# A change to a kernel

A Trainium2 kernel in raw Bass. Each change is traced through the code before it is run; then its result is given, and at the end why.

## The inputs

From the reference program:

~~~python
D_MODEL = 2048
BATCH = 1
SEQ = 256
DEPTH = 1
PLE_DIM = 256
CHUNK = 128
SGU_GROUPS = 8
SGU_GROUP_DIM = 128
SGU_WIDTH = SGU_GROUPS * SGU_GROUP_DIM
SB_HEADS = 8
SB_HEAD_DIM = 128
SB_WIDTH = SB_HEADS * SB_HEAD_DIM
Q_BLOCK = 128
FFN_HIDDEN = ((8 * D_MODEL + 3 * 256 - 1) // (3 * 256)) * 256
EPS = 1e-6
IN_COLS = 2 * SGU_WIDTH + 3 * SB_WIDTH + 2 * D_MODEL
N_MEM = 256
D_MIX = D_MODEL
D_CONV = 3 * D_MIX // 8
D_POOL = 3 * D_MIX // 8
D_XATT = D_MIX // 4
CONV_HEAD_DIM = 128
CONV_HEADS = D_CONV // CONV_HEAD_DIM
CONV_WIDTH = 3
POOL_WINDOWS = (2, 4, 8, 16)
POOL_GROUPS = len(POOL_WINDOWS)
POOL_GROUP_DIM = D_POOL // POOL_GROUPS
XATT_HEADS = 4
XATT_HEAD_DIM = D_XATT // XATT_HEADS
D_FF = ((8 * D_MODEL // 3 + 255) // 256) * 256
FFN_CONV_WIDTH = 3
D_IN = 3 * D_CONV + D_POOL + D_XATT
_drawn_inputs = setup_inputs
def setup_inputs(seed=0):
    out = dict(first_inputs(seed))
    for name, value in second_inputs(seed + 1).items():
        if name != "x":
            out[name + "_2"] = value
    return out
def setup_inputs(seed=0):
    import zlib
    import numpy as np
    out = dict(_drawn_inputs(seed))
    spreads = {}
    factors = {'sgu_norm_g': 4.246,
     'q_norm_g': 6.023,
     'k_norm_g': 6.213,
     'ple_norm_g': 6.022,
     'g_mem_2': 8.0,
     'pool_scale_2': 8.798,
     'ffn_conv_b_2': 26.861,
     'g_ffn_2': 5.13}
    for name, (base, spread) in spreads.items():
        noise = np.random.default_rng([zlib.crc32(name.encode()), seed]).standard_normal(out[name].shape)
        drawn = base * np.exp(spread * noise) if base else spread * noise
        out[name] = __import__('jax').numpy.asarray(drawn.astype(out[name].dtype))
    for name, factor in factors.items():
        out[name] = (out[name] * factor).astype(out[name].dtype)
    return out
~~~

## The kernel

This version passes the check below. Parts that the changes do not touch are left out, as marked.

~~~python
from contextlib import ExitStack
import numpy as np
import concourse.bass as bass
from concourse import mybir
P = 128
T = 256
D = 2048
KD = D // P
FF = 5632
KF = FF // P
EPS = 1e-6
RAW = 6
RING = 4
# ... lines 14 to 18 left out
AX_X = mybir.AxisListType.X
GAINS = (
# ... lines 21 to 27 left out
NCONST = sum(n for _, n in GAINS)
POOL_TILES = ((0, 0), (0, 1), (1, 0), (1, 1), (1, 2), (2, 1), (2, 2))
MIX_ORDER = (12, 14, 0, 2, 6, 8, 10, 4)
class Queue:
# ... lines 32 to 36 left out
    def wait(self, tokens):
        for token in tokens:
            if token is None:
                continue
            if isinstance(token, list):
                self.wait(token)
                continue
            sem, value = token
            if self.waited.get(sem.name, 0) < value:
                self.waited[sem.name] = value
                self.ops.append(lambda e, s=sem, v=value: e.wait_ge(s, v))
    def do(self, fn, *tokens):
        self.wait(tokens)
        self.n += 1
        self.ops.append(lambda e: fn(e).then_inc(self.sem, 1))
        return (self.sem, self.n)
    def plain(self, fn, *tokens):
        self.wait(tokens)
        self.ops.append(fn)
# ... lines 56 to 58 left out
class Loads:
# ... lines 60 to 62 left out
    def load(self, sem, dst, src, *tokens):
        self.count[sem.name] = self.count.get(sem.name, 0) + 16
        self.queue.plain(lambda e: e.dma_start(dst, src).then_inc(sem, 16), *tokens)
        return (sem, self.count[sem.name])
# ... lines 67 to 71 left out
class Chunk:
    def __init__(self, kind, after):
        self.kind = kind
        self.after = after
        self.drained = []
        self.reads = 0
        self.last = None
def two_block_kernel(nc, t, out):
    with ExitStack() as ctx:
        def sem(name):
            return ctx.enter_context(nc.semaphore(name))
# ... lines 83 to 87 left out
        def view(name, shape, offset, dt=F32):
            return nc.alloc_sbuf_tensor_at(name, shape, dt, offset=offset)
        ps = ctx.enter_context(nc.psum_tensor("ps", [P, 8, 512], F32))
        o_raw = reserve(RAW * 4096)
        o_wh = reserve(RING * 4096)
        o_wl = reserve(RING * 4096)
        o_x = reserve(16384)
        o_a = reserve(32768)
        o_b = reserve(90112)
        o_c = reserve(2560)
        o_m = reserve(1536)
        o_r = reserve(3072)
        o_s = reserve(256)
        o_t = reserve(8192)
        assert NCONST * 4 <= 2560 and place[0] <= nc.sbuf_usable_end
        raw = view("raw", [P, RAW, G], o_raw)
# ... lines 104 to 110 stand in the diff
        part = view("part", [P, T], o_r + 2048)
        small = view("small", [P, 64], o_s)
        tmp = view("tmp", [P, 2048], o_t)
        TA = tmp[:, 0:1024]
        TB = tmp[:, 1024:2048]
        ones = mats[:, 0, :]
        upper = mats[:, 1, :]
        strict = mats[:, 2, :]
# ... lines 119 to 126 stand in the diff
        rinv = small[:, 30:32]
        def parts(name, off_hi, off_lo, n):
            return Parts(view(name + "_hi", [P, n, T], off_hi, FR), view(name + "_lo", [P, n, T], off_lo, FR), n)
        h1 = parts("h1", o_a, o_a + 16384, 16)
        x1g = parts("x1g", o_a, o_a + 16384, 16)
        x2g = parts("x2g", o_a, o_a + 16384, 16)
        mg = parts("mg", o_a, o_a + 16384, 16)
        x4g = parts("x4g", o_a, o_a + 16384, 16)
        K = 1024
        U = view("U", [P, 8, T], o_b)
# ... lines 137 to 143 stand in the diff
        yb = parts("yb", o_b + 48 * K, o_b + 56 * K, 8)
        QN = view("QN", [P, 8, T], o_b + 64 * K)
        KN = view("KN", [P, 8, T], o_b + 72 * K)
        VA = view("VA", [P, 2, 1024], o_b + 80 * K)
        act1 = parts("act1", o_b, o_b + 44 * K, KF)
        act2 = parts("act2", o_b, o_b + 44 * K, KF)
        x3g = parts("x3g", o_b, o_b + 16 * K, 16)
        MR = view("MR", [P, 16, T], o_b + 32 * K)
        mix = parts("mix", o_b + 32 * K, o_b + 48 * K, 16)
        PR = view("PR", [P, 2, T], o_b + 80 * K)
        pp = parts("pp", o_b + 82 * K, o_b + 84 * K, 2)
        Z1 = view("Z1", [P, 12, T], o_b + 64 * K)
        KX = view("KX", [P, 4, T], o_b + 76 * K)
        VX = view("VX", [P, 2, 512], o_b + 80 * K)
# ... lines 158 to 160 left out
        O = view("O", [P, 16, T], o_a)
        s_slot = [sem(f"s_slot{i}") for i in range(RAW)]
        s_in = [sem(f"s_in{i}") for i in range(4)]
        s_cst, s_mats, s_misc, s_late, s_mem, s_out = (sem(n) for n in ("s_cst", "s_mats", "s_misc", "s_late", "s_mem", "s_out"))
        sp = Queue(sem("s_sp"))
        pe = Queue(sem("s_pe"))
        act = Queue(sem("s_act"))
        dve = Queue(sem("s_dve"))
        gp = Queue(sem("s_gp"))
        loads = Loads(sp)
        def gain(name, i):
            return cst[:, COL[name] + i:COL[name] + i + 1]
        granules = []
        todo = {}
# ... lines 175 to 183 stand in the diff
            if after is not None:
                at(chunk.last + RING, lambda s=chunk.last + RING: after(s, chunk))
            return chunk
# ... lines 187 to 195 stand in the diff
                for b in range(2):
                    norm["sum"] = pe.do(lambda e, b=b: e.matmul(
# ... lines 198 to 222 stand in the diff
                for i, c in enumerate(range(4 * j, 4 * j + 4)):
# ... lines 224 to 229 stand in the diff
            def third():
                norm_add(j, got["part"], norm)
# ... lines 232 to 240 stand in the diff
        def drain_rows(chunk, dst, norm, free=None):
            tok = []
            for b in range(2):
                tok.append(dve.do(lambda e, b=b: e.tensor_tensor(
                    dst[:, 2 * b:2 * b + 2, :], banks(chunk)[b].rearrange("p (k t) -> p k t", k=2), row(norm, 2),
                    ALU.mult), chunk.done, norm["tok"], free))
            chunk.drained = list(tok)
            return tok
        def residual(gname, dest, norm, free, n):
            def after(s, chunk):
                tok = []
                for b in range(2):
                    xs = X[:, 4 * n + 2 * b:4 * n + 2 * b + 2, :].rearrange("p k t -> p (k t)")
                    tok.append(dve.do(lambda e, b=b, xs=xs: e.tensor_tensor(xs, banks(chunk)[b], xs, ALU.add),
                                      chunk.done))
                chunk.drained = list(tok)
                spread(s + 1, n, X, lambda: tok, gname, dest, free, norm)
            return after
        norm1 = {"r": R[:], "rt": RT, "before": None}
        norm2 = {"r": R[:], "before": None}
        norm3 = {"r": R[:], "before": None}
        norm4 = {"r": R[:], "before": None}
# ... lines 263 to 280 stand in the diff
            def after(s, chunk):
                sl = slice(512 * n, 512 * n + 512)
                tok = [act.do(lambda e, b=b: e.activation(VS[:, b, sl], banks(chunk)[b], ACT.Gelu_apprx_tanh,
                                                          scale=RT[:, b:b + 1]), chunk.done, norm1["tok"])
                       for b in range(2)]
# ... lines 286 to 301 stand in the diff
                            v, v, ss[:, 4 * b:4 * b + 4].unsqueeze(2).broadcast_to([P, 4, P]), ALU.mult), g["r"], tok)
                at(s + 1, a)
                at(s + 2, b)
                at(s + 3, c)
                at(s + 4, d)
            return after
        vs_tok = {}
        u_tok = {}
        def after_u(n):
            def after(s, chunk):
                tok = drain_rows(chunk, U[:, 4 * n:4 * n + 4, :], norm1)
                def a():
                    u = U[:, 4 * n:4 * n + 4, :]
                    u_tok[n] = act.do(lambda e: e.activation(u, u, ACT.Gelu_apprx_tanh), tok)
# ... lines 316 to 325 left out
        bank_free = {4: None, 5: None, 6: None, 7: None}
        def sgu_pair(step, q):
            bk = 6 + q % 2
            g = {}
            def a():
                for i in range(2):
                    for b in range(2):
                        gg = 2 * q + i
                        g["mm"] = pe.do(lambda e, i=i, b=b, gg=gg: e.matmul(
                            ps[:, bk, i * T + b * P:i * T + b * P + P], VS[:, b, gg * P:(gg + 1) * P], WS[:, gg, :],
                            start=True, stop=True), vs_tok[q // 2], got_mats["wsm"], norm1["v"], bank_free[bk])
            def b():
                g["y"] = []
                for i in range(2):
                    gg = 2 * q + i
                    m = TA[:, i * T:(i + 1) * T].rearrange("p (b t) -> p b t", b=2)
                    tok = dve.do(lambda e, i=i, gg=gg, m=m: e.scalar_tensor_tensor(
                        m, ps[:, bk, i * T:(i + 1) * T].rearrange("p (b t) -> p b t", b=2), gain("sgu", gg),
                        BS[:, gg, :].unsqueeze(1).broadcast_to([P, 2, P]), ALU.mult, ALU.add), g["mm"])
                    bank_free[bk] = tok
                    g["y"].append(dve.do(lambda e, i=i, gg=gg: e.tensor_tensor(U[:, gg, :], U[:, gg, :],
                                                                               TA[:, i * T:(i + 1) * T], ALU.mult),
                                         tok, u_tok[q // 2]))
            def c():
                g["hi"] = act.do(lambda e: e.copy(ya.hi[:, 2 * q:2 * q + 2, :], U[:, 2 * q:2 * q + 2, :]), g["y"])
            def d():
                tok = dve.do(lambda e: e.tensor_tensor(ya.lo[:, 2 * q:2 * q + 2, :], U[:, 2 * q:2 * q + 2, :],
                                                       ya.hi[:, 2 * q:2 * q + 2, :].bitcast(F32), ALU.subtract), g["hi"])
                ya.ready[2 * q] = ya.ready[2 * q + 1] = tok
            at(step, a)
            at(step + 1, b)
            at(step + 2, c)
            at(step + 3, d)
        def after_qk(dst, g_ap, n):
            def after(s, chunk):
                d4 = dst[:, 4 * n:4 * n + 4, :]
# ... lines 362 to 368 stand in the diff
                def b():
                    for i in range(2):
# ... lines 371 to 390 stand in the diff
        def after_va(n):
            def after(s, chunk):
                sl = slice(512 * n, 512 * n + 512)
                tok = [act.do(lambda e, b=b: e.activation(VA[:, b, sl], banks(chunk)[b], ACT.Copy,
                                                          scale=RT[:, b:b + 1]), chunk.done) for b in range(2)]
                chunk.drained = list(tok)
                va_tok.extend(tok)
            return after
        sg_tok = {}
        def after_gate(n):
            def after(s, chunk):
                dst = SG[:, 4 * n:4 * n + 4, :]
                tok = drain_rows(chunk, dst, norm1)
                def a():
                    sg_tok[n] = act.do(lambda e: e.activation(dst, dst, ACT.Sigmoid), tok)
# ... lines 406 to 420 left out
        attention_from = len(granules) + RING + 1
        for n in range(8):
            last_in = gemm_chunk(t["w_in"], "T", h1, pairs16, after_gate(n), 10 + n)
        LT = tmp[:, 0:384]
        def head(step, h):
# ... lines 426 to 428 left out
            z = ps[:, 4, 0:384]
            tail = ps[:, 5, 0:384]
            blocks = LM.rearrange("p (b c) -> p b c", b=3)[:, 0:3:2, :]
            mask2 = strict.unsqueeze(1).broadcast_to([P, 2, P])
            g = {}
            def f0():
                pe.do(lambda e: e.matmul(ps[:, 4, 0:256], KN[:, h, 0:P], QN[:, h, :], start=True, stop=True),
# ... lines 436 to 441 stand in the diff
            def f2():
                g["lb"] = dve.do(lambda e: e.scalar_tensor_tensor(LB, z, 0.0, LT, ALU.min, ALU.subtract),
                                 g["l"], g["z"], head_tok.get(("o", h - 2)))
                head_tok["lt"] = g["lb"]
                g["lm"] = dve.do(lambda e: e.tensor_tensor(LM, LB, z, ALU.subtract), g["lb"])
                bank_free[4] = g["lm"]
                g["lmm"] = dve.do(lambda e: e.tensor_tensor(blocks, blocks, mask2, ALU.mult), g["lm"])
            def f3():
                pe.do(lambda e: e.matmul(ps[:, 5, 0:256], upper, LM[:, 0:256], start=True, stop=True),
                      g["lmm"], bank_free[5])
                pe.do(lambda e: e.matmul(ps[:, 5, P:T], ones, LM[:, 256:384], start=False, stop=True,
                                         skip_group_check=True))
                g["t"] = pe.do(lambda e: e.matmul(ps[:, 5, 256:384], upper, LM[:, 256:384], start=True, stop=True))
            def f4():
                g["arg"] = dve.do(lambda e: e.tensor_tensor(LB, tail, LB, ALU.add), g["t"])
                bank_free[5] = g["arg"]
            def f5():
                g["w"] = act.do(lambda e: e.activation(LM, LB, ACT.Exp), g["arg"], g["t"])
            def f6():
                g["wm"] = dve.do(lambda e: e.tensor_tensor(blocks, blocks, mask2, ALU.mult), g["w"])
            def f7():
                pe.do(lambda e: e.matmul(ps[:, 6, 0:T], VA[:, 0, h * P:(h + 1) * P], LM[:, 0:256], start=True,
                                         stop=True), g["wm"], va_tok, bank_free[6])
                g["o"] = pe.do(lambda e: e.matmul(ps[:, 6, P:T], VA[:, 1, h * P:(h + 1) * P], LM[:, 256:384],
                                                  start=False, stop=True, skip_group_check=True))
                head_tok[("o", h)] = g["o"]
            def f8():
                hi = dve.do(lambda e: e.tensor_copy(yb.hi[:, h, :], ps[:, 6, 0:T]), g["o"])
# ... lines 470 to 480 stand in the diff
                for b in range(2):
                    v = SG[:, 4 * n + 2 * b:4 * n + 2 * b + 2, :].rearrange("p k t -> p (k t)")
                    tok.append(dve.do(lambda e, b=b, v=v: e.tensor_tensor(v, banks(chunk)[b], v, ALU.mult),
                                      chunk.done, sg_tok[n]))
                chunk.drained = list(tok)
                ua_tok[n] = tok
            return after
        ua_tok = {}
        def after_ub(n):
            def after(s, chunk):
                tok = []
                for b in range(2):
                    v = SG[:, 16 + 4 * n + 2 * b:16 + 4 * n + 2 * b + 2, :].rearrange("p k t -> p (k t)")
                    tok.append(dve.do(lambda e, b=b, v=v: e.tensor_tensor(TA[:, b * 512:(b + 1) * 512], banks(chunk)[b],
                                                                          v, ALU.mult),
                                      chunk.done, sg_tok[4 + n], head_tok[("o", 7)], head_tok["lt"]))
                chunk.drained = list(tok)
# ... lines 498 to 500 left out
                def a():
                    g["hi"] = act.do(lambda e: e.copy(merged.hi[:, 4 * n:4 * n + 4, :], ta), m)
                def b():
                    tk = dve.do(lambda e: e.tensor_tensor(merged.lo[:, 4 * n:4 * n + 4, :], ta,
                                                          merged.hi[:, 4 * n:4 * n + 4, :].bitcast(F32), ALU.subtract),
                                g["hi"])
                    for c in range(4 * n, 4 * n + 4):
                        merged.ready[c] = tk
# ... lines 509 to 517 left out
        def after_ffn1(n):
            def after(s, chunk):
                ta = TA.rearrange("p (k t) -> p k t", k=4)
                tok = drain_rows(chunk, ta, norm2, part_tok.get("ta"))
# ... lines 522 to 525 left out
                def a():
                    g["s"] = act.do(lambda e: e.activation(gt, gt, ACT.Silu), tok)
                def b():
                    g["m"] = dve.do(lambda e: e.tensor_tensor(gt, gt, up, ALU.mult), g["s"])
                def c():
                    g["hi"] = act.do(lambda e: e.copy(hi, gt), g["m"])
# ... lines 532 to 560 left out
        def after_pgate(n):
            def after(s, chunk):
                ta = TA.rearrange("p (k t) -> p k t", k=4)
                tok = drain_rows(chunk, ta, norm3, part_tok["ta"])
                def a():
                    gate_tok[n] = act.do(lambda e: e.activation(TA, TA, ACT.Sigmoid), tok)
                at(s + 1, a)
            return after
        def after_ple(n):
            def after(s, chunk):
                def a():
                    tok = [dve.do(lambda e, b=b: e.tensor_tensor(TA[:, b * 512:(b + 1) * 512], banks(chunk)[b],
# ... lines 573 to 578 stand in the diff
                    spread(s + 2, n, X, lambda: xt, "mix", x3g, lambda: out1.done, norm4)
                at(s + 1, a)
# ... lines 581 to 593 stand in the diff
            spread(mem_at + 3 * j, j, MR, lambda: got_mats["mr"], "mem", mg, lambda: last_pg.done, normm)
        kv_tok = {}
        def after_kx(s, chunk):
            kv_tok["k"] = drain_rows(chunk, KX, normm)
        def after_vx(s, chunk):
            kv_tok["v"] = [act.do(lambda e, b=b: e.activation(VX[:, b, :], banks(chunk)[b], ACT.Copy,
                                                              scale=RTM[:, b:b + 1]), chunk.done, normm["tok"])
                           for b in range(2)]
            chunk.drained = list(kv_tok["v"])
        gemm_chunk(t["w_kv"], "T", mg, pairs16, after_kx, 0)
        kv_last = gemm_chunk(t["w_kv"], "N", mg, pairs16, after_vx, 1)
        x_at = kv_last.last + RING + 1
        SC = float(P) ** -0.5
        xt_tok = {}
        def xhead(step, h):
# ... lines 609 to 611 left out
            def f0():
# ... lines 613 to 616 left out
            def f1():
# ... lines 618 to 626 left out
            def f2():
# ... lines 628 to 632 left out
            def f3():
                for m in range(2):
                    for b in range(2):
                        g["t"] = pe.do(lambda e, m=m, b=b: e.transpose(
                            ps[:, 5, m * T + b * P:m * T + b * P + P], pr[:, b * T + m * P:b * T + m * P + P], ident[:]),
                            g["p"], bank_free[5], got_mats["pr"])
                xt_tok["t"] = g["t"]
            def f4():
                g["c"] = dve.do(lambda e: e.tensor_copy(pt, ps[:, 5, :]), g["t"], xt_tok.get("o"))
                bank_free[5] = g["c"]
            def f5():
                for m in range(2):
                    g["o"] = pe.do(lambda e, m=m: e.matmul(ps[:, 6, 0:T], VX[:, m, h * P:(h + 1) * P],
                                                           pt[:, m * T:(m + 1) * T], start=m == 0, stop=m == 1),
                                   g["c"], kv_tok["v"], bank_free[6])
                xt_tok["o"] = g["o"]
            def f6():
                hi = dve.do(lambda e: e.tensor_copy(mix.hi[:, 12 + h, :], ps[:, 6, 0:T]), g["o"])
# ... lines 651 to 660 stand in the diff
        pt_tok = {}
        def pool_tile(step, i):
            v = Z1[:, 4 + i, :]
            flags = {0: (), 1: ("m4",), 2: ("m4",), 3: ("m4", "m8"), 4: ("m4", "m8", "m16"), 5: ("m4", "m8", "m16")}[i]
            g = {}
            def a():
                k0 = dve.do(lambda e: e.tensor_tensor(W1[:, 1:], v[:, 1:], v[:, 0:T - 1], ALU.add),
                            z_tok[1], z_tok[2], part_tok["tb"])
                k1 = dve.do(lambda e: e.tensor_copy(W1[:, 0:1], v[:, 0:1]))
                src, dst, sh = W1, W2, 2
                for f in flags:
                    k0, k1 = (
                        dve.do(lambda e, src=src, dst=dst, sh=sh, f=f: e.scalar_tensor_tensor(
                            dst[:, sh:], src[:, 0:T - sh], gain(f, i), src[:, sh:], ALU.mult, ALU.add), k0, k1),
                        dve.do(lambda e, src=src, dst=dst, sh=sh: e.tensor_copy(dst[:, 0:sh], src[:, 0:sh])))
                    src, dst, sh = dst, src, 2 * sh
# ... lines 677 to 681 left out
            def b():
                g["hi"] = act.do(lambda e: e.copy(pool.hi[:, i, :], v), g["v"], kv_last.done)
            def c():
                pool.ready[i] = dve.do(lambda e: e.tensor_tensor(pool.lo[:, i, :], v, pool.hi[:, i, :].bitcast(F32),
                                                                 ALU.subtract), g["hi"])
# ... lines 687 to 697 left out
        def conv_tile(step, j):
            cc, cx, cb = (where[f"{n}{j}"] for n in ("cc", "cx", "cb"))
            g = {}
            def a():
                k = dve.do(lambda e: e.tensor_tensor(cc, cc, cx, ALU.mult), [z_tok[n] for n in sorted(z_tok)])
                o = dve.do(lambda e: e.tensor_scalar(CW, cc, gain("conv", 12 + j), None, ALU.mult), k)
                o = dve.do(lambda e: e.scalar_tensor_tensor(CW[:, 1:], cc[:, 0:T - 1], gain("conv", 6 + j), CW[:, 1:],
                                                            ALU.mult, ALU.add), o)
                o = dve.do(lambda e: e.scalar_tensor_tensor(CW[:, 2:], cc[:, 0:T - 2], gain("conv", j), CW[:, 2:],
                                                            ALU.mult, ALU.add), o)
                g["z"] = dve.do(lambda e: e.tensor_tensor(cb, cb, CW, ALU.mult), o)
            def b():
                g["hi"] = act.do(lambda e: e.copy(mix.hi[:, j, :], cb), g["z"])
            def c():
                mix.ready[j] = dve.do(lambda e: e.tensor_tensor(mix.lo[:, j, :], cb, mix.hi[:, j, :].bitcast(F32),
                                                                ALU.subtract), g["hi"])
            at(step, a)
            at(step + 1, b)
            at(step + 2, c)
        conv_at = {0: (0, 1), 1: (2,), 2: (3,), 3: (4, 5)}
# ... lines 718 to 724 stand in the diff
                for c in range(3):
                    src = bk[c // 2][:, (c % 2) * T:(c % 2 + 1) * T]
                    m = 6 + 3 * q + c
                    hi = dve.do(lambda e, src=src, m=m, c=c: e.tensor_scalar(mix.hi[:, m, :], src,
                                                                             gain("pscale", 3 * q + c), None,
                                                                             ALU.mult), chunk.done)
                    mix.ready[m] = dve.do(lambda e, src=src, m=m, c=c: e.scalar_tensor_tensor(
                        mix.lo[:, m, :], src, gain("pscale", 3 * q + c), mix.hi[:, m, :].bitcast(F32),
                        ALU.mult, ALU.subtract), hi)
# ... lines 734 to 740 stand in the diff
            def after(s, chunk):
                F = TA.rearrange("p (k t) -> p k t", k=4)
                C = TB.rearrange("p (k t) -> p k t", k=4)
                tok = drain_rows(chunk, F, norm5, part_tok.get("fa"))
# ... lines 745 to 747 left out
                def a():
                    g["c"] = [act.do(lambda e, c=c: e.activation(C[:, c, :], F[:, c, :], ACT.Identity,
                                                                 scale=gain("fconv", 176 + 4 * n + c),
                                                                 bias=gain("fbias", 4 * n + c)), tok, part_tok["tb"])
                              for c in range(4)]
                def b():
                    g["o"] = []
                    for c in range(4):
                        o = dve.do(lambda e, c=c: e.scalar_tensor_tensor(
                            C[:, c, 1:], F[:, c, 0:T - 1], gain("fconv", 88 + 4 * n + c), C[:, c, 1:],
                            ALU.mult, ALU.add), g["c"][c])
                        g["o"].append(o)
                    for c in range(4):
                        g["o"][c] = dve.do(lambda e, c=c: e.scalar_tensor_tensor(
                            C[:, c, 2:], F[:, c, 0:T - 2], gain("fconv", 4 * n + c), C[:, c, 2:],
                            ALU.mult, ALU.add), g["o"][c])
                    part_tok["fa"] = g["o"]
# ... lines 765 to 781 left out
        def after_down(n):
            def after(s, chunk):
# ... lines 784 to 788 left out
                chunk.drained = list(tok)
                g = {}
                def a():
                    g["sq"] = act.do(lambda e: e.activation(
                        TB, X[:, 4 * n:4 * n + 4, :].rearrange("p k t -> p (k t)"), ACT.Square), tok, part_tok["tb"])
                def b():
                    part_tok["tb"] = dve.do(lambda e: e.tensor_reduce(part[:], TB.rearrange("p (k t) -> p t k", k=4),
                                                                      AX_X, ALU.add), g["sq"], part_tok["pe"])
                def c():
                    norm_add(n, part_tok["tb"], norm6)
                    part_tok["pe"] = norm6["sum"]
                def d():
                    fin[n] = [act.do(lambda e, c=c: e.activation(X[:, c, :], X[:, c, :], ACT.Copy,
                                                                 scale=gain("fin", c)), part_tok["tb"])
# ... lines 803 to 807 left out
                if n == 3:
                    norm_end(s + 4, norm6)
            return after
        for n in range(4):
            down = gemm_chunk(t["w_down"], "T", act2, pairs44, after_down(n), n)
        def finish():
            for q in range(8):
                sl = slice(2 * q, 2 * q + 2)
                on = gp if q % 3 == 2 else dve
                fin[("o", q)] = on.do(lambda e, sl=sl: e.tensor_tensor(O[:, sl, :], X[:, sl, :], row(norm6, 2), ALU.mult),
                                      norm6["tok"], fin[q // 2], down.done)
            for q in range(8):
                sl = slice(2 * q, 2 * q + 2)
# ... lines 821 to 831 stand in the diff
        in_tok = [None] * total
        def fetch(i):
            slot = i % RAW
            in_tok[i] = loads.load(s_slot[slot], raw[:, slot, :], granules[i][1], lo_tok[i - RAW] if i >= RAW else None)
        def multiply(i):
            chunk, _, operand, k0, first, last = granules[i]
# ... lines 838 to 847 stand in the diff
                tiles = [(k0 + a, c, 4 * a + c) for a in range(2) for c in range(4)]
            need += [operand.ready[k] for k in sorted({k for k, _, _ in tiles})]
            assert all(x is not None for x in need)
            pe.wait(need)
            mms = []
            if chunk.kind == "N":
                for a in range(2):
# ... lines 855 to 857 left out
                    for b in range(2):
                        x_hi = operand.hi[:, k, b * P:(b + 1) * P]
                        x_lo = operand.lo[:, k, b * P:(b + 1) * P]
# ... lines 861 to 864 left out
            else:
                opened = set()
                for n, (k, c, wi) in enumerate(tiles):
                    dst = bk[c // 2][:, (c % 2) * T:(c % 2 + 1) * T]
# ... lines 869 to 878 left out
            dst, lhs, rhs, start, stop = mms[-1]
# ... lines 880 to 888 left out
        pe.wait([got_mats["mats"]])
# ... lines 890 to 894 left out
        while s < steps or todo:
            if s < total:
                free = pe_tok[s - RING] if s >= RING else None
# ... lines 898 to 927 left out
def stream(w, order=None):
# ... lines 929 to 938 left out
def kernel(**inputs):
# ... lines 940 to 964 left out
    cst = np.concatenate([
# ... lines 966 to 994 left out
~~~

## The check

Each version is built for the chip and then run in the instruction-level simulator with its race detector on. The run must end, and the outputs must be finite and agree with the reference within bounds. A version can fail by a data race, a semaphore race, a deadlock, NaN or inf, wrong values, a read of memory that it has not written, or a refusal by the build. The simulator fills memory that was never written with NaN and refuses most reads of bytes that still belong to an earlier tile.

## Change 1, to the kernel above

~~~diff
--- before.py
+++ after.py
@@ -104,7 +104,7 @@
         wh = view("wh", [P, RING, G], o_wh, FR)
         wl = view("wl", [P, RING, G], o_wl, FR)
         X = view("X", [P, 16, T], o_x)
-        cst = view("cst", [P, NCONST], o_c)
+        cst = view("cst", [P, NCONST + 1], o_c)
         mats = view("mats", [P, 3, P], o_m)
         R = view("R", [P, T], o_r)
         RM = view("RM", [P, T], o_r + 1024)
@@ -119,8 +119,11 @@
         RT = small[:, 0:2]
         RTM = small[:, 2:4]
         SS = small[:, 4:20]
-        gqs = small[:, 20:21]
-        eps = small[:, 21:22]
+        gqs = cst[:, NCONST:NCONST + 1]
+        vt = small[:, 20:22]
+        wt = small[:, 22:24]
+        SV = small[:, 32:48]
+        SW = small[:, 48:64]
         mx = small[:, 24:26]
         nb = small[:, 26:28]
         sums = small[:, 28:30]
@@ -137,7 +140,9 @@
         VS = view("VS", [P, 2, 1024], o_b + 8 * K)
         WS = view("WS", [P, 8, P], o_b + 16 * K)
         BS = view("BS", [P, 8, P], o_b + 20 * K)
-        tri = view("tri", [P, P], o_b + 24 * K)
+        QV = view("QV", [P, 1024], o_b + 24 * K)
+        QW = view("QW", [P, 1024], o_b + 28 * K)
+        tri = view("tri", [P, P], o_b + 72 * K)
         SG = view("SG", [P, 32, T], o_b)
         merged = parts("merged", o_b, o_b + 16 * K, 16)
         ya = parts("ya", o_b + 32 * K, o_b + 40 * K, 8)
@@ -175,9 +180,15 @@
         step_of = {}
         def at(step, fn):
             todo.setdefault(step, []).append(fn)
-        def gemm_chunk(src, kind, operand, order, after=None, index=0):
+        def gemm_chunk(src, kind, operand, order, after=None, index=0, bank=None):
             chunk = Chunk(kind, after)
-            chunk.first = len(granules)
+            if bank is None:
+                chunk.before = chunks[-2] if len(chunks) > 1 else None
+                chunk.bank = 2 * (len(chunks) % 2)
+                chunks.append(chunk)
+            else:
+                chunk.bank = bank
+                chunk.before = None
             for i, k0 in enumerate(order):
                 granules.append((chunk, src[index, i], operand, k0, i == 0, i == len(order) - 1))
             chunk.last = len(granules) - 1
@@ -187,9 +198,9 @@
         pairs16 = tuple(range(0, 16, 2))
         chunks = []
         def banks(chunk):
-            b = 2 * (chunk.number % 2)
+            b = chunk.bank
             return ps[:, b, :], ps[:, b + 1, :]
-        def norm_add(j, p_tok, norm):
+        def norm_add(j, p_tok, norm, part=part):
             norm["sum"] = pe.do(lambda e: e.matmul(ps[:, 7, 0:T], ones, part[:], start=j == 0, stop=j == 3),
                                 p_tok, norm["before"] if j == 0 else None)
             if norm.get("rt") is not None:
@@ -198,25 +209,35 @@
                         ps[:, 6, b:b + 1], part[:, b * P:(b + 1) * P], ones[:, 0:1],
                         start=j == 0 and b == 0, stop=j == 3, skip_group_check=True))
         def norm_end(step, norm):
+            r, rt = norm["r"], norm.get("rt")
             def root():
-                norm["v"] = act.do(lambda e: e.activation(norm["r"], ps[:, 7, 0:T], ACT.Sqrt, scale=1.0 / D, bias=eps),
-                                   norm["sum"])
-                if norm.get("rt") is not None:
-                    norm["v"] = act.do(lambda e: e.activation(norm["rt"], ps[:, 6, 0:2], ACT.Sqrt, scale=1.0 / D,
-                                                              bias=eps))
+                v = dve.do(lambda e: e.tensor_scalar(part[:], ps[:, 7, 0:T], 1.0 / D, EPS, ALU.mult, ALU.add),
+                           norm["sum"])
+                norm["v"] = act.do(lambda e: e.activation(r, part[:], ACT.Sqrt), v)
+                if rt is not None:
+                    v = dve.do(lambda e: e.tensor_scalar(vt, ps[:, 6, 0:2], 1.0 / D, EPS, ALU.mult, ALU.add))
+                    norm["v"] = act.do(lambda e: e.activation(rt, vt, ACT.Sqrt), v)
             def invert():
-                norm["tok"] = dve.do(lambda e: e.reciprocal(norm["r"], norm["r"]), norm["v"])
-                if norm.get("rt") is not None:
-                    norm["tok"] = dve.do(lambda e: e.reciprocal(norm["rt"], norm["rt"]))
+                norm["tok"] = inverse(r, part[:], TB[:, 0:T], norm["v"], part_tok["tb"])
+                if rt is not None:
+                    norm["tok"] = inverse(rt, vt, wt, norm["v"])
+                part_tok["tb"] = norm["tok"]
             at(step, root)
             at(step + 1, invert)
-        def spread(step, j, src, src_tok, gname, dest, free, norm):
+        def inverse(r, v, w, *tokens):
+            k = dve.do(lambda e: e.reciprocal(r, r), *tokens)
+            k = dve.do(lambda e: e.scalar_tensor_tensor(w, r, -0.5, r, ALU.mult, ALU.mult), k)
+            k = dve.do(lambda e: e.tensor_tensor(w, w, v, ALU.mult), k)
+            return dve.do(lambda e: e.scalar_tensor_tensor(r, w, 1.5, r, ALU.add, ALU.mult), k)
+        def spread(step, j, src, src_tok, gname, dest, free, norm, gap=4, squares=True):
             got = {}
             def first():
                 got["hi"] = []
                 for c in range(4 * j, 4 * j + 4):
                     got["hi"].append(act.do(lambda e, c=c: e.activation(dest.hi[:, c, :], src[:, c, :], ACT.Copy,
                                                                         scale=gain(gname, c)), src_tok(), free()))
+                if not squares:
+                    return
                 got["sq"] = act.do(lambda e: e.activation(TB, src[:, 4 * j:4 * j + 4, :].rearrange("p k t -> p (k t)"),
                                                           ACT.Square), part_tok.get("tb"))
             def second():
@@ -224,6 +245,8 @@
                     dest.ready[c] = dve.do(lambda e, c=c: e.scalar_tensor_tensor(
                         dest.lo[:, c, :], src[:, c, :], gain(gname, c), dest.hi[:, c, :].bitcast(F32),
                         ALU.mult, ALU.subtract), got["hi"][i])
+                if not squares:
+                    return
                 got["part"] = dve.do(lambda e: e.tensor_reduce(part[:], TB.rearrange("p (k t) -> p t k", k=4), AX_X,
                                                                ALU.add), got["sq"], part_tok.get("pe"))
                 part_tok["tb"] = got["part"]
@@ -232,9 +255,10 @@
                 part_tok["pe"] = norm["sum"]
             at(step, first)
             at(step + 1, second)
-            at(step + 2, third)
-            if j == 3:
-                norm_end(step + 3, norm)
+            if squares:
+                at(step + gap, third)
+            if squares and j == 3:
+                norm_end(step + gap + 1, norm)
         part_tok = {}
         def row(norm, n):
             return norm["r"].unsqueeze(1).broadcast_to([P, n, T])
@@ -263,18 +287,35 @@
         normm = {"r": RM[:], "rt": RTM, "before": None}
         norm5 = {"r": R[:], "before": None}
         norm6 = {"r": R[:], "before": None}
-        t_cst = loads.load(s_cst, cst[:], t["cst"])
+        t_cst = loads.load(s_cst, cst[:, 0:NCONST], t["cst"])
         t_x = [loads.load(s_in[0], X[:, 0:4, :], t["x"][:, 0:4, :])]
         t_w0 = []
         def start_loads():
             t_x.append(loads.load(s_in[1], X[:, 4:8, :], t["x"][:, 4:8, :]))
         t_gq = dve.do(lambda e: e.tensor_scalar(gqs, gain("gq", 0), float(P) ** -0.5, None, ALU.mult), t_cst)
-        t_eps = dve.do(lambda e: e.memset(eps, EPS))
         got_mats = {}
-        act.wait([t_cst, t_eps])
+        act.wait([t_cst])
         dve.wait([t_cst])
         def first_x(j):
-            spread(j, j, X, lambda: t_x[j], "attn", h1, lambda: None, norm1)
+            spread(j, j, X, lambda: t_x[j], "attn", h1, lambda: None, None, squares=False)
+            sq, to = (TB, part) if j % 2 == 0 else (TA, RM)
+            g = {}
+            def a():
+                g["sq"] = act.do(lambda e: e.activation(sq, X[:, 4 * j:4 * j + 4, :].rearrange("p k t -> p (k t)"),
+                                                        ACT.Square), t_x[j], sq_tok.get(("b", j - 2)))
+            def b():
+                g["p"] = sq_tok[("b", j)] = dve.do(lambda e: e.tensor_reduce(
+                    to[:], sq.rearrange("p (k t) -> p t k", k=4), AX_X, ALU.add), g["sq"], sq_tok.get(("c", j - 2)))
+                part_tok["tb"] = g["p"]
+            def c():
+                norm_add(j, g["p"], norm1, to)
+                part_tok["pe"] = sq_tok[("c", j)] = norm1["sum"]
+            at(1 + j, a)
+            at(2 + j, b)
+            at(4 + j, c)
+            if j == 3:
+                norm_end(8, norm1)
+        sq_tok = {}
         for j in range(4):
             first_x(j)
         def after_vsgu(n):
@@ -286,16 +327,18 @@
                 chunk.drained = list(tok)
                 g = {}
                 ss = SS[:, 8 * n:8 * n + 8]
+                sv = SV[:, 8 * n:8 * n + 8]
                 def a():
                     g["sq"] = act.do(lambda e: e.activation(TA.rearrange("p (b c) -> p b c", b=2), VS[:, :, sl],
                                                             ACT.Square), tok)
                 def b():
-                    g["s"] = dve.do(lambda e: e.tensor_reduce(ss, TA.rearrange("p (g c) -> p g c", c=P), AX_X, ALU.add),
-                                    g["sq"])
+                    k = dve.do(lambda e: e.tensor_reduce(ss, TA.rearrange("p (g c) -> p g c", c=P), AX_X, ALU.add),
+                               g["sq"])
+                    g["s"] = dve.do(lambda e: e.tensor_scalar(sv, ss, 1.0 / P, EPS, ALU.mult, ALU.add), k)
                 def c():
-                    g["v"] = act.do(lambda e: e.activation(ss, ss, ACT.Sqrt, scale=1.0 / P, bias=eps), g["s"])
+                    g["v"] = act.do(lambda e: e.activation(ss, sv, ACT.Sqrt), g["s"])
                 def d():
-                    g["r"] = dve.do(lambda e: e.reciprocal(ss, ss), g["v"])
+                    g["r"] = inverse(ss, sv, SW[:, 0:8], g["v"])
                     for b in range(2):
                         v = VS[:, b, sl].rearrange("p (g c) -> p g c", c=P)
                         vs_tok[n] = dve.do(lambda e, b=b, v=v: e.tensor_tensor(
@@ -362,7 +405,6 @@
                 tok = drain_rows(chunk, d4, norm1)
                 g = {}
                 p45 = ps[:, 4:6, :]
-                tb2 = TB.rearrange("p (b c) -> p b c", b=2)
                 def a():
                     g["sq"] = act.do(lambda e: e.activation(TB, d4.rearrange("p k t -> p (k t)"), ACT.Square),
                                      tok, part_tok["tb"])
@@ -371,20 +413,22 @@
                         g["mm"] = pe.do(lambda e, i=i: e.matmul(ps[:, 4 + i, :], ones, TB[:, i * 512:(i + 1) * 512],
                                                                 start=True, stop=True), g["sq"], bank_free[4 + i])
                 def c():
-                    g["v"] = act.do(lambda e: e.activation(tb2, p45, ACT.Sqrt, scale=1.0 / P, bias=eps), g["mm"])
-                    bank_free[4] = bank_free[5] = g["v"]
+                    v = dve.do(lambda e: e.tensor_scalar(QV[:].rearrange("p (b c) -> p b c", b=2), p45, 1.0 / P, EPS,
+                                                         ALU.mult, ALU.add), g["mm"])
+                    bank_free[4] = bank_free[5] = v
+                    g["v"] = act.do(lambda e: e.activation(TB, QV[:], ACT.Sqrt), v)
                 def d():
-                    g["r"] = dve.do(lambda e: e.reciprocal(TB, TB), g["v"])
+                    g["r"] = inverse(TB, QV[:], QW[:], g["v"])
                 def f():
                     qk_tok.append(dve.do(lambda e: e.scalar_tensor_tensor(
                         d4.rearrange("p k t -> p (k t)"), d4.rearrange("p k t -> p (k t)"), g_ap, TB,
                         ALU.mult, ALU.mult), g["r"], t_gq))
                     part_tok["tb"] = qk_tok[-1]
                 at(s + 1, a)
-                at(s + 2, b)
-                at(s + 3, c)
-                at(s + 4, d)
-                at(s + 4, f)
+                at(s + 3, b)
+                at(s + 4, c)
+                at(s + 5, d)
+                at(s + 6, f)
             return after
         qk_tok = []
         va_tok = []
@@ -436,6 +480,7 @@
                       qk_tok, bank_free[4], got_mats["mats"])
                 g["z"] = pe.do(lambda e: e.matmul(ps[:, 4, 256:384], KN[:, h, P:T], QN[:, h, P:T], start=True, stop=True))
             def f1():
+                act.plain(lambda e: e.preload_act_table_set("natural_log_exp_and_others"))
                 g["a"] = act.do(lambda e: e.activation(LT, z, ACT.Abs), g["z"], qk_tok, head_tok.get("lt"))
                 g["e"] = act.do(lambda e: e.activation(LT, LT, ACT.Exp, scale=-1.0), g["a"])
                 g["l"] = act.do(lambda e: e.activation(LT, LT, ACT.Ln, bias=1.0), g["e"])
@@ -470,11 +515,11 @@
                 yb.ready[h] = dve.do(lambda e: e.tensor_tensor(yb.lo[:, h, :], ps[:, 6, 0:T],
                                                                yb.hi[:, h, :].bitcast(F32), ALU.subtract), hi)
                 bank_free[6] = yb.ready[h]
-            for i, f in enumerate((f0, f1, f2, f3, f4, f5, f6, f7, f8)):
+            for i, f in zip((0, 1, 3, 5, 6, 7, 8, 10, 11), (f0, f1, f2, f3, f4, f5, f6, f7, f8)):
                 at(step + i, f)
         head_tok = {}
         for h in range(8):
-            head(attention_from + 3 + 7 * h, h)
+            head(attention_from + 7 * h, h)
         def after_ua(n):
             def after(s, chunk):
                 tok = []
@@ -573,6 +618,7 @@
                                                                  TA[:, b * 512:(b + 1) * 512], ALU.mult),
                                   chunk.done, gate_tok[n]) for b in range(2)]
                     chunk.drained = list(tok)
+                    bank_free[4] = bank_free[5] = tok
                     xs = X[:, 4 * n:4 * n + 4, :]
                     xt = dve.do(lambda e: e.tensor_tensor(xs, xs, TA.rearrange("p (k t) -> p k t", k=4), ALU.add), tok)
                     part_tok["ta"] = xt
@@ -581,13 +627,14 @@
             return after
         for n in range(4):
             last_pg = gemm_chunk(t["w_ple_gate"], "T", x2g, pairs16, after_pgate(n), n)
-            gemm_chunk(t["w_ple"], "T", pp, (0,), after_ple(n), n)
+            gemm_chunk(t["w_ple"], "T", pp, (0,), after_ple(n), n, 4)
         z_tok = {}
         def after_z(name, dst, i0):
             def after(s, chunk):
-                z_tok[name] = drain_rows(chunk, dst[:, i0:i0 + 4, :], norm4)
-            return after
-        mem_at = len(granules) + RING + 6
+                at(s + (3 if name == 0 else 1), lambda: z_tok.update({name: drain_rows(chunk, dst[:, i0:i0 + 4, :],
+                                                                                      norm4)}))
+            return after
+        mem_at = len(granules) + RING + 9
         for n in range(3):
             gemm_chunk(t["w_in2"], "T", x3g, pairs16, after_z(n, Z1, 4 * n), n)
         for j in range(4):
@@ -651,10 +698,10 @@
                 mix.ready[12 + h] = dve.do(lambda e: e.tensor_tensor(mix.lo[:, 12 + h, :], ps[:, 6, 0:T],
                                                                      mix.hi[:, 12 + h, :].bitcast(F32), ALU.subtract), hi)
                 bank_free[6] = mix.ready[12 + h]
-            for i, f in enumerate((f0, f1, f2, f3, f4, f5, f6)):
+            for i, f in zip((0, 1, 3, 5, 6, 8, 9), (f0, f1, f2, f3, f4, f5, f6)):
                 at(step + i, f)
         for h in range(4):
-            xhead(x_at + 1 + 4 * h, h)
+            xhead(x_at + 1 + 5 * h, h)
         W1 = TB[:, 0:T]
         W2 = TB[:, T:2 * T]
         scr = TB[:, 1008:1024]
@@ -718,7 +765,7 @@
         for n in range(4):
             ch = gemm_chunk(t["w_in2"], "T", x3g, pairs16, after_z(3 + n, Z2, 4 * n), 3 + n)
             for i, j in enumerate(conv_at[n]):
-                conv_tile(ch.last + RING + 1 + i, j)
+                conv_tile(ch.last + RING + 2 + i, j)
         def after_pool(q):
             def after(s, chunk):
                 bk = banks(chunk)
@@ -734,7 +781,7 @@
                 chunk.drained = [mix.ready[6 + 3 * q + 2]]
             return after
         for q in range(2):
-            gemm_chunk(t["pool_w"], "P", pool, (3 * q,), after_pool(q), q)
+            gemm_chunk(t["pool_w"], "P", pool, (3 * q,), after_pool(q), q, 4 + 2 * q)
         for n in range(4):
             gemm_chunk(t["w_out"], "T", mix, MIX_ORDER, residual("ffn2", x4g, norm5, lambda: None, n), n)
         def after_ffn2(n):
@@ -821,11 +868,6 @@
                 fin["out"] = loads.load(s_out, out[:, sl, :], O[:, sl, :], fin[("o", q)])
             sp.wait([fin["out"]])
         at(len(granules) + RING + 8, finish)
-        chunk_list = []
-        for g_ in granules:
-            if g_[4]:
-                g_[0].number = len(chunk_list)
-                chunk_list.append(g_[0])
         total = len(granules)
         lo_tok = [None] * total
         pe_tok = [None] * total
@@ -838,10 +880,11 @@
             r = i % RING
             bk = banks(chunk)
             need = [lo_tok[i]]
-            if first and chunk.number >= 2:
-                before = chunk_list[chunk.number - 2]
-                assert before.drained
-                need.append(before.drained)
+            if first and chunk.before is not None:
+                assert chunk.before.drained
+                need.append(chunk.before.drained)
+            if chunk.bank >= 4:
+                need += [x for x in (bank_free[chunk.bank], bank_free[chunk.bank + 1]) if x is not None]
             if chunk.kind == "P":
                 tiles = [(k0 + a, c, wi) for wi, (a, c) in enumerate(POOL_TILES)]
             else:
~~~

### Trace

1. Hunks in order.
- `cst` grows by one column; `gqs` moves into it; `eps` goes; `vt`, `wt`, `SV`, `SW` take `small` columns 20:22, 22:24, 32:48, 48:64.
- `QV`, `QW` at o_b+24K and +28K; `tri` moves to o_b+72K.
- `gemm_chunk` gets `bank` and `before`; `number` and `chunk_list` go.
- `norm_add` takes a `part`; `norm_end` computes v on DVE, then Sqrt and `inverse` (scratch TB).
- `spread` gets `gap=4` and `squares`; `first_x` alternates TB/part with TA/RM.
- `after_vsgu` and `after_qk` use `inverse`; qk steps move to 1, 3, 4, 5, 6.
- Heads: table preload, new offsets, start 3 steps earlier.
- ple chunks to banks 4,5; z drains deferred; `mem_at` +3; xhead offsets and spacing 5; conv +1; pool chunks to banks 4,5 and 6,7.

2. `cst` width. The indices used (`fconv` up to 176+88, `fbias` 88, `conv` 18, several of 16) and the rest come to 618 columns; one more gives 2476 bytes of 2560. The list itself is left out. The DMA now targets `cst[:, 0:NCONST]`, and DVE writes column NCONST after `t_cst`; the bytes are disjoint. The reader waits on `t_gq`. `small` has 64 columns: SS ends at 20, vt 20:22, wt 22:24, mx 24:26, rinv 30:32, SV from 32, SW to 64. No overlap.

3. Placement at o_b. WS is 16..20K, BS 20..24K, QV 24..28K, QW 28..32K, ya starts at 32K. SG covers 0..32K, but its tiles 24..31 are drained by gate chunk 6 on, after all qk work on DVE, where `f` has waited on the last `inverse` token. `tri` at 72K shares bytes with KN. Could KN be drained before tri is read? The tri reader produces `wsm`, and `sgu_pair` makes PE wait for `got_mats["wsm"]`; a k drain needs a later PE `chunk.done`, provided the pairs are issued first. The lines setting that order are left out; the index order u, k, q fits.

4. First norm. `b` runs at 2,3,4,5 and `c` at 4,5,6,7. At step 4 both c(0) and b(2) run; `at` appends, and first_x(0) registered first, so c(0) sets `("c",0)` before b(2) waits on it and overwrites `part`. Step 5 does the same for c(1), b(3) and RM. a(2) at step 3 waits `("b",0)` before rewriting TB. Root at 8 waits the last sum, after which no PE read of `part` is pending. The second tensor_scalar, on bank 6, has no token, but the rt matmuls assign `norm["sum"]` last and DVE already waited on it. Invert is at 9; the first drain is at 7+4 = 11.

5. `inverse`: w = -0.5·r·r, w·v, then (w+1.5)·r, a Newton step for v^-1/2. Each link carries k; the Trainium skill (VectorE) warns that DRAIN does not make a same-engine read-after-write safe, and these waits supply it. Scalars are immediates and outputs are SBUF fp32; at most one operand of each tensor_scalar is PSUM. Legal.

6. Is `part` or TB overwritten between root and invert? Residual n=3: spread at s+1, second s+2, third s+5, root s+6, invert s+7; the next 8-granule chunk drains at s+8. For memory, spreads are 3 apart with gap 4: third(j) is at 3j+4 and second(j+1) is also at 3j+4. Registration order puts third(j) first, and `part_tok["pe"]` then holds the right PE token. The same step is safe.

7. norm4, with p = last ple granule: s = p+4, root p+11, invert p+12. z0 ends at p+8, normally drained at p+12; the added 3 gives p+15. Its banks return to z2, whose first granule is p+17 and cannot be multiplied before that. mem_at = p+14; memory invert is p+29, and kx drains at p+36. Its bank 7 writes begin after a DVE token later than norm4's root. Closed.

8. qk: mm at s+3, v at s+4, inverse s+5, f s+6; the next qk chunk squares at s+9. Both `bank_free` entries carry the DVE read of banks 4,5. QV is rewritten by DVE only after it waited on the ACT Sqrt. Heads start at len+5, without the old +3. If a qk chunk were last, its step b would collide with head 0 in bank 4. The issuing lines are left out; w_in indices before gate 10 give v, u, k, q, then va at 8,9, so q ends 16 granules earlier. With va last, f precedes the head by 12 steps.

9. Heads, spacing 7: f7(h) at 10 coincides with f2(h+1). f2 waits only `("o", h - 2)`, which needs LB/LM alternating by h; that token implies it, though the slices are left out. f7(h) at 10 precedes f2(h+2) at 17. Bank 4 frees at 3, bank 5 at 6, bank 6 at 11, all before reuse at 7, 12 and 17. The preload names the set with exp and ln; the Trainium skill (ScalarE) says abs is in every set.

10. ple banks. PE waits `bank_free[4]` and `[5]`, later set to the DVE token list, which `Queue.wait` accepts. Excluding ple from `chunks` keeps parity: each chunk takes the bank of `chunks[-2]` and waits its `drained`, set well before.

11. xheads: f3(h) at 5 shares a step with f0(h+1) and registers first; f2(h+1) at 8 follows it; `pt` is rewritten at 11 after o(h) at 8. With k = kv_last.last the final f6 is at k+30. pool1 is granule k+34, so `bank_free[6]` is final. Is bank 7, whose `bank_free` is stale, protected? Its last reader is the memory root on DVE; PE has since waited on later DVE tokens such as pool.ready. After pool, bank 7 is next written by norm5, whose `p_tok` is a DVE token after the pool reads. No race.

12. Conv and z: the drain is at ch.last+5, conv at ch.last+6, so `z_tok` exists. Tiles 4,5 are ready by ch.last+9; w_out reaches pair 4 at granule ch.last+10. w_out0 waits z5 and w_out1 waits z6, both drained. norm6: root s+4, invert s+5, before finish.

13. Forecast: the riskiest new access is the shared bank 4 and `part` reuse under the shifted steps; bank 4 closes by `bank_free` with the k chunks ahead of va, `part` by registration order with `part_tok["pe"]`. The remaining doubt lies in left-out lines. The version should pass.

Verdict before the run: it passes the check (chance of passing: 79 in 100).

### Result

The version passed the check.

## Why change 1 passed

A near version failed with a data race:

~~~text
RaceCondition: Single-core race (core 0)
WRITE(part_57) without proper synchronization with prior op READ(part_57) which is PE instruction #13, but this WRITE is only synchronized with PE instructions through #0.
Prior Instruction I-8572 :  PE Matmult wait:S[s_dve]>=8 out=[dt.float32@ps_set+3584:[[4096, 128], [1, 256]]] in=[dt.float32@part_57_set:[[256, 128], [1, 256]], dt.float32@mats_54_set:[[384, 128], [1, 128]]] start_tensor_calc=True stop_tensor_calc=False tile_size=(128, 128) tile_position=(0, 0)  update:S[s_pe]++1
[cut]
~~~

From that version to this one (the hunks that bear on the fault; one other is left out):

~~~diff
--- before.py
+++ after.py
@@ -201,5 +201,5 @@
             b = chunk.bank
             return ps[:, b, :], ps[:, b + 1, :]
-        def norm_add(j, p_tok, norm):
+        def norm_add(j, p_tok, norm, part=part):
             norm["sum"] = pe.do(lambda e: e.matmul(ps[:, 7, 0:T], ones, part[:], start=j == 0, stop=j == 3),
                                 p_tok, norm["before"] if j == 0 else None)
@@ -230,5 +230,5 @@
             k = dve.do(lambda e: e.tensor_tensor(w, w, v, ALU.mult), k)
             return dve.do(lambda e: e.scalar_tensor_tensor(r, w, 1.5, r, ALU.add, ALU.mult), k)
-        def spread(step, j, src, src_tok, gname, dest, free, norm, gap=4):
+        def spread(step, j, src, src_tok, gname, dest, free, norm, gap=4, squares=True):
             got = {}
             def first():
@@ -244,4 +246,6 @@
                         dest.lo[:, c, :], src[:, c, :], gain(gname, c), dest.hi[:, c, :].bitcast(F32),
                         ALU.mult, ALU.subtract), got["hi"][i])
+                if not squares:
+                    return
                 got["part"] = dve.do(lambda e: e.tensor_reduce(part[:], TB.rearrange("p (k t) -> p t k", k=4), AX_X,
                                                                ALU.add), got["sq"], part_tok.get("pe"))
@@ -252,6 +256,7 @@
             at(step, first)
             at(step + 1, second)
-            at(step + gap, third)
-            if j == 3:
+            if squares:
+                at(step + gap, third)
+            if squares and j == 3:
                 norm_end(step + gap + 1, norm)
         part_tok = {}
@@ -293,5 +298,23 @@
         dve.wait([t_cst])
         def first_x(j):
-            spread(j, j, X, lambda: t_x[j], "attn", h1, lambda: None, norm1)
+            spread(j, j, X, lambda: t_x[j], "attn", h1, lambda: None, None, squares=False)
+            sq, to = (TB, part) if j % 2 == 0 else (TA, RM)
+            g = {}
+            def a():
+                g["sq"] = act.do(lambda e: e.activation(sq, X[:, 4 * j:4 * j + 4, :].rearrange("p k t -> p (k t)"),
+                                                        ACT.Square), t_x[j], sq_tok.get(("b", j - 2)))
+            def b():
+                g["p"] = sq_tok[("b", j)] = dve.do(lambda e: e.tensor_reduce(
+                    to[:], sq.rearrange("p (k t) -> p t k", k=4), AX_X, ALU.add), g["sq"], sq_tok.get(("c", j - 2)))
+                part_tok["tb"] = g["p"]
+            def c():
+                norm_add(j, g["p"], norm1, to)
+                part_tok["pe"] = sq_tok[("c", j)] = norm1["sum"]
+            at(1 + j, a)
+            at(2 + j, b)
+            at(4 + j, c)
+            if j == 3:
+                norm_end(8, norm1)
+        sq_tok = {}
         for j in range(4):
             first_x(j)
~~~

The easiest place to break was `part` in the first norm, where the x granules come one step apart but `norm_add` runs late. In the near version `first_x` called `spread` with `gap=4`. Block j was reduced into `part` at step j+1 and read by PE at step j+4. The reductions of blocks 1 and 2, at steps 2 and 3, came before `third` of block 0 at step 4, so `part_tok.get("pe")` was still None and they carried no PE wait.

The message fits. The reader is the matmul into `ps_set+3584`, which is bank 7 (7×512), with `start_tensor_calc=True`, so block 0. The write is ordered "only" through PE #0. The writer is not named; likely it is block 1's reduction.

This version alternates `(TB, part)` with `(TA, RM)`, and `b` waits on `sq_tok.get(("c", j - 2))`. b(2) and c(0) share step 4 and b(3) and c(1) share step 5. c is registered first, so the token exists. b(0) and b(1) are first users of their buffers. TB and TA are guarded by `("b", j - 2)`, and root at 8 follows c(3) at 7.

The deciding rule comes from the message: a DVE overwrite must be ordered after the PE read. The architecture page likewise says that engines run in parallel and synchronize only through semaphores.

The trace in hindsight. The forecast was right, and step 4 decided it: it ran `b` at 2 to 5 and `c` at 4 to 7, and found the token set before b(2) and b(3) wait on it. Step 13 credits `part` to `part_tok["pe"]`; that serves the `spread` norms, while the first norm rests on `sq_tok`, as step 4 has it. The issue order of the w_in chunks in steps 3 and 8 was a guess over left-out lines, and registration order assumes the left-out loop runs each step's list in order. The pass shows the simulator found no fault in these places; it does not show the guessed order itself. Chip behaviour was not run.

To carry over. When a change delays the reader of a shared scratch buffer in a software-pipelined schedule, list for each trip the step at which the writer looks up its token and the step at which the reader sets it; a lookup that comes first yields no wait for that read.
